# A change to a kernel

A Trainium2 kernel in Tile. Each change is traced through the code before it is run; then its result is given, and at the end why.

## The inputs

From the reference program:

~~~python
D_MODEL = 1024
BATCH = 1
SEQ = 1024
DEPTH = 1
D_MIX = 2 * D_MODEL
D_SSM = D_MIX // 2
SSM_HEAD_DIM = 64
SSM_HEADS = D_SSM // SSM_HEAD_DIM
SSM_GROUPS = 2
SSM_HEADS_PER_GROUP = SSM_HEADS // SSM_GROUPS
D_STATE = 128
D_CONV = 5
CHUNK = 128
D_XBC = D_SSM + 2 * SSM_GROUPS * D_STATE
D_ATTN = D_MIX - D_SSM
ATTN_HEADS = 8
ATTN_HEAD_DIM = D_ATTN // ATTN_HEADS // 2
ATTN_V_DIM = 2 * ATTN_HEAD_DIM
Q_BLOCK = 128
D_IN_PROJ = D_SSM + D_XBC + 2 * SSM_HEADS + 4 * D_ATTN
ALPHA = (2.0 * DEPTH) ** 0.25
BETA = (8.0 * DEPTH) ** -0.25
LN_EPS = 1e-5
RMS_EPS = 1e-5
kernel_name = "hybrid_ssd_diffattn_deepnorm_encoder"
_first_inputs = setup_inputs
_narrow_inputs = setup_inputs
~~~

The reference program's inputs, by name, type and shape:

~~~text
x: float32 [1, 1024, 1024]
ln_emb_g: float32 [1024]
ln_emb_b: float32 [1024]
w_in: float32 [1, 1024, 6688]
conv_w: float32 [1, 5, 1536]
conv_b: float32 [1, 1536]
A_log_fwd: float32 [1, 16]
A_log_bwd: float32 [1, 16]
dt_bias_fwd: float32 [1, 16]
dt_bias_bwd: float32 [1, 16]
D_skip: float32 [1, 16]
ssm_norm_g: float32 [1, 1024]
lambda_q1: float32 [1, 64]
lambda_k1: float32 [1, 64]
lambda_q2: float32 [1, 64]
lambda_k2: float32 [1, 64]
subln_g: float32 [1, 128]
w_out: float32 [1, 2048, 1024]
ln_g: float32 [1, 1024]
ln_b: float32 [1, 1024]
~~~

## The kernel

This version passes the check below. Parts that the changes do not touch are left out, as marked.

~~~python
import math
from contextlib import ExitStack
import concourse.bass as bass
import concourse.tile as tile
from concourse import mybir
from concourse.masks import make_identity
from concourse._compat import with_exitstack
F32 = mybir.dt.float32
F32R = mybir.dt.float32r
F16 = mybir.dt.float16
U32 = mybir.dt.uint32
AF = mybir.ActivationFunctionType
ALU = mybir.AluOpType
PSUM = bass.MemoryType.PSUM
DRAM = bass.MemoryType.DRAM
S = 1024
D = 1024
KB = 8
NCH = 8
NB = 52
Z0, X0, DT0 = 0, 1024, 2560
Q0, K0, V0, G0 = 2592, 3616, 4640, 5664
EPS = 1e-5
ALPHA = 2.0 ** 0.25
LANES = dict(weights=(0, 0.8), channels=(1, 1.2), steps=(2, 1.6), z_tail=(2, 0.8), conv=(3, 1), v_tail=(3, 0.4), states=(4.4, 0.8), diag=(4.125, 0.6), maps=(4.4, 0.6), gate=(4.375, 0.2), finish=(4.2, 2), scores=(4, 0.8), combine=(4.125, 0.6), values=(4.25, 0.4), fill=(9, 0.8), rows_out=(9, 0.2), y_out=(9, 3), residuals=(9, 2), project_out=(9, 2))
def col_bcast(ap, n):
    return ap.unsqueeze(len(ap.shape)).broadcast_to(list(ap.shape) + [n])
def _tiles(args):
    return [a.tensor.name for a in args if hasattr(a, "tensor")]
def _width(ap):
    n = 1
    for s in ap.shape[1:]:
        n *= s
    return n
class Loom:
    def __init__(self, tc):
        self.tc = tc
        self.free = {}
        self.ready = {}
        self.used = {}
        self.by = {}
        self.busy = {}
        self.held = set()
        self.lanes = []
        self.count = 0
# ... lines 46 to 62 left out
    def slot(self, key, start, cost):
        busy = self.busy.setdefault(key, [])
        i = len(busy)
        while i and busy[i - 1][1] > start:
            i -= 1
        while i < len(busy) and busy[i][0] - start < cost:
            start = max(start, busy[i][1])
            i += 1
        busy.insert(i, (start, start + cost))
        del busy[:-300]
        return start
    def add(self, gen, name=None):
        rank, margin = LANES[name or gen.__name__]
        self.lanes.append([0.0, rank, self.count, gen, None, margin])
        self.count += 1
# ... lines 78 to 103 left out
    def __init__(self, loom, engine, key, cost, pinned=False):
        self.loom, self.engine, self.key, self.cost, self.pinned = loom, engine, key, cost, pinned
    def __getattr__(self, op):
        f = getattr(self.engine, op)
        def call(*args, **kw):
            r = f(*args, **kw)
            if self.pinned:
                self.loom.tc.keep_in_program_order(r)
            args = list(args)
            out = kw.pop("out") if "out" in kw else args.pop(0)
            outs = [out] + ([kw.pop("accum_out")] if "accum_out" in kw else [])
            ins = [a for a in args + list(kw.values()) if hasattr(a, "shape")]
            func = next((a for a in args if isinstance(a, AF)), kw.get("op"))
            self.loom.note(self.key, self.cost(op, out, ins, func), _tiles(outs), _tiles(ins))
            return r
        return call
class Pool:
    def __init__(self, loom, pool, under=(), fifo=True):
        self.loom, self.pool, self.rings, self.fifo = loom, pool, {}, fifo
        self.base = max([0.0] + [max(loom.ready.get(t, 0.0), loom.used.get(t, 0.0))
                                 for p in under for ring in p.rings.values() for t in ring])
    def tile(self, shape, dtype, name, tag=None, bufs=1):
        t = self.pool.tile(list(shape), dtype, name=name, tag=tag or name, bufs=bufs)
        ring = self.rings.setdefault(tag or name, [])
        if len(ring) == bufs:
            last = {o: max(self.loom.ready.get(o, 0.0), self.loom.used.get(o, 0.0)) for o in ring}
            old = ring[0] if self.fifo else min(ring, key=lambda o: (o in self.loom.held, last[o]))
            ring.remove(old)
            self.loom.ready[t.name] = last[old]
        else:
            self.loom.ready[t.name] = self.base
        ring.append(t.name)
        return t
def _pe_cost(op, out, ins, func=None):
    n = _width(out)
    if op == "transpose":
        return 0.107
    if ins[0].dtype == F32R:
        return max(0.107, n * 0.000417 + 0.003)
    return max(0.214, n * 0.00167)
def _dve_cost(op, out, ins, func=None):
    n = _width(out)
    if op == "reciprocal":
        return 0.06 + n * 0.0083
    if op in ("bn_stats", "tensor_reduce"):
        return 0.06 + _width(ins[0]) * 0.00105
    fast = op in ("tensor_scalar", "tensor_copy") and ins[0].space != PSUM
    return 0.07 + n * (0.00055 if fast else 0.00105)
_table = {AF.Silu: "silu", AF.Exp: "exp", AF.Ln: "exp"}
def _act_cost(op, out, ins, func=None, state=[None]):
    cost = 0.12 + _width(out) * 0.00083
    table = _table.get(func, state[0])
    if table != state[0]:
        state[0] = table
        cost += 1.3
    return cost
def _pool_cost(op, out, ins, func=None):
    if op == "tensor_scalar":
        return 0.07 + _width(out) * 0.001
    return 0.07 + _width(out) * (0.00225 if func is not ALU.pow else 0.4)
def _dma_cost(op, out, ins, func=None):
    return 0.05 + out.shape[0] * _width(out) * 4 / 300e3
# ... lines 166 to 173 left out
):
    nc = tc.nc
    loom = Loom(tc)
    T = Engine(loom, nc.tensor, "PE", _pe_cost, pinned=True)
    V = Engine(loom, nc.vector, "DVE", _dve_cost)
    A = Engine(loom, nc.scalar, "ACT", _act_cost)
    P = Engine(loom, nc.gpsimd, "POOL", _pool_cost)
    VO = Engine(loom, nc.vector, "DVE", _dve_cost, pinned=True)
    AO = Engine(loom, nc.scalar, "ACT", _act_cost, pinned=True)
    SP = Engine(loom, nc.sync, "DMA", _dma_cost)
    x, out = x[0], out[0]
    w_in, w_out, conv_w = w_in[0], w_out[0], conv_w[0]
    def open_pool(stack, name, under=(), **kw):
        return Pool(loom, stack.enter_context(tc.tile_pool(name=name, bufs=1, **kw)), under, kw.get("space") != PSUM)
    const = open_pool(ctx, "const")
    dr = open_pool(ctx, "dr", space=DRAM)
    pm = open_pool(ctx, "pm", space=PSUM)
    px = ctx.enter_context(ExitStack())
    hp = open_pool(px, "hp", side="right")
    wp = open_pool(px, "wp", side="right")
    def bank(shape=(128, 512)):
        return pm.tile(shape, F32, name="bk", bufs=4)
    def dma(dst, src):
        SP.dma_start(dst, src)
    def transpose(dst, src, n=128):
        T.transpose(dst, src, ident[:n, :n])
    ident = const.tile([128, 128], F32, name="ident")
    make_identity(nc, ident)
    ones = const.tile([128, 128], F32, name="ones")
    P.memset(ones, 1.0)
    ones_r = const.tile([128, 128], F32R, name="ones_r")
    V.tensor_copy(ones_r, ones)
    mhalf = const.tile([128, 1], F32, name="mhalf")
    P.memset(mhalf, -0.5)
    dist = const.tile([128, 1920], F16, name="dist")
    cols = const.tile([128, 104], F32, name="cols")
    bro = const.tile([128, 80], F32, name="bro")
    neg_lam = const.tile([128, 1], F32, name="neg_lam")
    c_eg, c_eb, c_cw, c_cb, c_sg, c_sub = 0, 8, 16, 76, 88, 96
    a_log, dt_bias, d_skip = bro[:, 0:32], bro[:, 32:64], bro[:, 64:80]
    mv = [const.tile([128, 2], F32, name=f"mv{b}") for b in range(NCH)]
    rstd = [const.tile([128, 1], F32, name=f"rstd{b}") for b in range(NCH)]
    h_hi = [[hp.tile([128, 512], F32R, name=f"hh{h}_{k}") for k in range(KB)] for h in range(2)]
    h_lo = [[hp.tile([128, 512], F32R, name=f"hl{h}_{k}") for k in range(KB)] for h in range(2)]
    h_done = [0, 0]
    h_used = [0, 0]
    def stage_w(col, i, pool, bufs):
        st = pool.tile([128, 4, 128], F32, name="wst", bufs=bufs)
        return st, w_in[512 * i:512 * i + 512, col:col + 128].rearrange("(k p) n -> p k n", p=128)
    def places_w():
        return [wp.tile([128, 4, 128], F32R, name=n, bufs=4) for n in ("whi", "wlo")]
    def split_w(st, hi, lo, act=A):
        act.copy(hi, st)
        P.tensor_sub(lo, st, hi.bitcast(F32))
        return hi, lo
    class Block:
        def __init__(self, col, evac, when=None, after=None):
            self.col, self.evac, self.when, self.after = col, evac, when, after
            self.w, self.begun = [], 0
            self.pair = self.last = False
    queue = []
    def weights():
        for n in range(NB):
            yield lambda: len(queue) > n
            b = queue[n]
            if b.w:
                continue
            before = queue[n - 1]
            yield lambda: before.begun > 0
            sts = []
            for i in range(2):
                st, src = stage_w(b.col, i, wp, 2)
                yield st
                dma(st, src)
                sts.append(st)
            if not before.pair:
                yield lambda: before.begun > 1
            for st in sts:
                hi, lo = places_w()
                yield (st, hi)
                b.w.append(split_w(st, hi, lo))
    def fill():
        n = 0
        while n < NB:
            yield lambda: len(queue) > n
            blocks = [queue[n]]
            if blocks[0].pair:
                blocks.append(queue[n + 1])
            n += len(blocks)
            for b in blocks:
                if b.when is not None:
                    yield b.when
            for half in range(2):
                for b in blocks:
                    ps = bank()
                    loom.held.add(ps.name)
                    yield ps
                    for k in range(KB):
                        if h_done[half] <= k:
                            yield lambda: h_done[half] > k
                        if len(b.w) <= k // 4:
                            yield lambda: len(b.w) > k // 4
                        hi, lo = b.w[k // 4]
                        yield (hi, lo, h_hi[half][k], h_lo[half][k])
                        hi, lo = hi[:, k % 4, :], lo[:, k % 4, :]
                        T.matmul(ps, hi, h_hi[half][k], start=(k == 0), stop=False)
                        T.matmul(ps, hi, h_lo[half][k], start=False, stop=False)
                        T.matmul(ps, lo, h_hi[half][k], start=False, stop=(k == KB - 1))
                        if k == 0:
                            b.begun += 1
                        if b.last:
                            h_used[half] = k + 1
                    b.evac(half, ps)
                    loom.held.remove(ps.name)
                    if half and b.after is not None:
                        b.after()
    y_dram = [dr.tile([128, 16, 128], F32, name=f"yd{k}") for k in range(8)]
    acs_dr = [dr.tile([16, NCH, 128], F32, name=f"acs_d{d}") for d in range(2)]
    zd = [dr.tile([NCH, 128, 512], F32, name=f"zd{g}") for g in range(2)]
    g0x = px.enter_context(ExitStack())
    g0p = open_pool(g0x, "g0p", side="right")
    sx = ctx.enter_context(ExitStack())
    s_p = open_pool(sx, "s_p", space=PSUM)
    sp = open_pool(sx, "sp")
    late = {}
    def sbank(shape=(128, 512)):
        return s_p.tile(shape, F32, name="sb", bufs=4)
    sel = sp.tile([64, 32], F32, name="sel")
    V.tensor_add(sel, ident[0:64, 0:32], ident[0:64, 32:64])
    dts, acs, nacs, ef, dec, wend = [
        sp.tile([128, 2, NCH, 16], F32, name=n) for n in ("dts", "acs", "nacs", "ef", "dec", "wend")]
    an = sp.tile([128, 32], F32, name="an")
    class Group:
        def __init__(self):
            self.x_done = 0
            self.bc = {}
            self.z_done = 0
            self.fwd = 0
            self.diag = [0, 0]
            self.gate = self.started = 0
            self.prepared = False
            self.q = []
    G = [Group(), Group()]
    conv_turn = [0, 0]
    def conv_block(b, when, dst_of, after):
        hold = {}
        def evac(half, ps):
            if half == 0:
                raw = hold["raw"] = g0p.tile([128, S + 4], F32, name="raw", bufs=2)
                P.memset(raw[:, 0:2], 0.0)
                P.memset(raw[:, S + 2:S + 4], 0.0)
            A.copy(hold["raw"][:, 2 + 512 * half:514 + 512 * half], ps)
        def tap(k):
            return cols[:, c_cw + 12 * k + b:c_cw + 12 * k + b + 1]
        def conv():
            turn = conv_turn[0]
            conv_turn[0] += 1
            yield lambda: conv_turn[1] == turn
            raw, dst = hold["raw"], dst_of()
            yield raw
            VO.tensor_scalar(dst, raw[:, 0:S], tap(0), cols[:, c_cb + b:c_cb + b + 1],
                            op0=ALU.mult, op1=ALU.add)
            for k in range(1, 5):
                yield dst
                VO.scalar_tensor_tensor(dst, raw[:, k:k + S], tap(k), dst,
                                       op0=ALU.mult, op1=ALU.add)
            yield dst
            A.activation(dst, dst, AF.Silu)
            yield from after(dst)
            conv_turn[1] += 1
        queue.append(Block(X0 + 128 * b, evac, when, lambda: loom.add(conv())))
    def to_tokens(src, put):
        for half in range(2):
            pt = bank((128, 4, 128))
            yield (src, pt)
            for j in range(4):
                c = 4 * half + j
                transpose(pt[:, j, :], src[:, 128 * c:128 * c + 128])
            put(half, pt)
    def bc_block(g, name, when=None):
        def after(dst):
            G[g].bc[name] = dst
            return
            yield
        conv_block((8 if name == "b" else 10) + g, when,
                   lambda: sp.tile([128, S], F32, name=name + "_ch"), after)
    def x_block(g, j, when=None):
        gr = G[g]
        def dst():
            if j == 0:
                gr.xt = [(late["yl"] if g else g0p).tile([128, 4, 512], F32, name=f"xt{h}")
                         for h in range(2)]
            return g0p.tile([128, S], F32, name="xc")
        def after(xc):
            yield from to_tokens(
                xc, lambda half, pt: A.copy(gr.xt[half][:, :, 128 * j:128 * j + 128], pt))
            gr.x_done += 1
        conv_block(4 * g + j, when, dst, after)
    def z_block(g, j, when=None):
        def evac(half, ps):
            zr = late["sq"].tile([128, 512], F32, name="zr", bufs=2)
            A.copy(zr, ps)
            def tail():
                pt = bank((128, 4, 128))
                yield (zr, pt)
                for i in range(4):
                    transpose(pt[:, i, :], zr[:, 128 * i:128 * i + 128])
                zs = late["sq"].tile([128, 4, 128], F32, name="zs", tag="zr", bufs=2)
                A.activation(zs, pt, AF.Silu)
                dma(zd[g][4 * half:4 * half + 4, :, 128 * j:128 * j + 128].rearrange("c p n -> p c n"), zs)
                G[g].z_done += 1
            loom.add(tail(), "z_tail")
        queue.append(Block(Z0 + 512 * g + 128 * j, evac, when))
    with tc.tile_pool(name="dp", bufs=1) as dp_, tc.tile_pool(name="p0", bufs=1) as p0_:
        dp, p0 = Pool(loom, dp_), Pool(loom, p0_)
        rows = p0.tile([128, 128], F32, name="rows")
        P.memset(rows, 0.0)
        P.iota(dist, pattern=[[-1, 1920]], base=896, channel_multiplier=1,
               allow_small_or_imprecise_dtypes=True)
        up = dp.tile([128, 128], F32, name="up")
        low = dp.tile([128, 128], F32, name="low")
        up_i = sp.tile([128, 128], U32, name="up_i")
        wd = dp.tile([128, KB, 32], F32, name="wd")
        wd2 = dp.tile([128, KB, 64], F32R, name="wd2")
        dtc = dp.tile([64, S], F32, name="dtc")
        sm = [dp.tile([128, 2, NCH, 16], F32, name=f"sm{i}") for i in range(4)]
        xn = {}
        def load_x(b):
            xn[b] = p0.tile([128, D], F32, name="xb", bufs=8)
            dma(xn[b], x[128 * b:128 * b + 128, :])
        nmr = [p0.tile([128, 1], F32, name=f"nmr{b}") for b in range(NCH)]
        def row_stats(b):
            st = p0.tile([128, 2, 6], F32, name="st", bufs=4)
            for j in range(2):
                VO.bn_stats(st[:, j, :], xn[b][:, 512 * j:512 * j + 512])
            VO.bn_aggr(mv[b], st)
            ve = p0.tile([128, 1], F32, name="ve", bufs=4)
            P.tensor_scalar(ve, mv[b][:, 1:2], EPS, 1.0, op0=ALU.add, op1=ALU.mult)
            P.tensor_tensor(rstd[b], ve, mhalf, op=ALU.pow)
            P.tensor_scalar(nmr[b], mv[b][:, 0:1], rstd[b], -1.0, op0=ALU.mult, op1=ALU.mult)
        def row_norm(b, eng, t=slice(0, D)):
            if eng is VO:
                VO.tensor_scalar(xn[b][:, t], xn[b][:, t], mv[b][:, 0:1], rstd[b],
                                 op0=ALU.subtract, op1=ALU.mult)
            else:
                AO.activation(xn[b][:, t], xn[b][:, t], AF.Identity, scale=rstd[b], bias=nmr[b])
        def load_rows():
            for r, src in ((c_eg, ln_emb_g), (c_eb, ln_emb_b)):
                dma(rows[r:r + 8, :], src.rearrange("(k p) -> k p", p=128))
            for r, src in ((c_cb, conv_b[0]), (c_sg, ssm_norm_g[0]), (c_sub, subln_g[0])):
                n = src.shape[0] // 128
                dma(rows[r:r + n, :], src.rearrange("(k p) -> k p", p=128))
            dma(rows[c_cw:c_cw + 60, :], conv_w.rearrange("t (k p) -> (t k) p", p=128))
        def to_channels():
            for half in range(2):
                for kk in range(0, KB, 4):
                    pts = [sbank() for _ in range(4)]
                    for js in ((0, 1, 2), (3,)):
                        for k in range(kk, kk + 4):
                            for j in js:
                                b = 4 * half + j
                                yield (xn[b], pts[k - kk])
                                transpose(pts[k - kk][:, 128 * j:128 * j + 128],
                                          xn[b][:, 128 * k:128 * k + 128])
                            if j < 3:
                                continue
                            t = p0.tile([128, 512], F32, name="ht", bufs=4)
                            g_c, b_c = cols[:, c_eg + k:c_eg + k + 1], cols[:, c_eb + k:c_eb + k + 1]
                            hi, lo = h_hi[half][k], h_lo[half][k]
                            AO.activation(t, pts[k - kk], AF.Identity, scale=g_c, bias=b_c)
                            VO.tensor_copy(hi, t)
                            if k % 2 == 0:
                                VO.tensor_sub(lo, t, hi.bitcast(F32))
                            else:
                                P.tensor_sub(lo, t, hi.bitcast(F32))
                            h_done[half] = k + 1
                            if half == 0 and k in (1, 3):
                                b = first[k // 2]
                                b[0].w.append(split_w(b[1], *places_w(), act=AO))
                            if half == 0 and k % 2 == 1:
                                row_stats(4 + k // 2)
                                if k > 1:
                                    row_norm(3 + k // 2, AO if k == 5 else VO)
                if half == 0:
                    row_norm(7, VO)
            AO.activation(dist, dist, AF.Abs)
            AO.activation(dist, dist, AF.Copy, scale=-1.0)
        def lambdas():
            lq = dp.tile([128, 4, 64], F32, name="lq")
            for i, src in enumerate((lambda_q1, lambda_k1, lambda_q2, lambda_k2)):
                dma(lq[:, i, :], src[0].partition_broadcast(128))
            lp = dp.tile([128, 2, 64], F32, name="lp")
            ls = dp.tile([128, 2], F32, name="ls2")
            V.tensor_mul(lp[:, 0, :], lq[:, 0, :], lq[:, 1, :])
            V.tensor_mul(lp[:, 1, :], lq[:, 2, :], lq[:, 3, :])
            V.tensor_reduce(ls, lp, axis=mybir.AxisListType.X, op=ALU.add)
            A.activation(ls, ls, AF.Exp)
            V.tensor_sub(ls[:, 0:1], ls[:, 0:1], ls[:, 1:2])
            V.tensor_scalar(neg_lam, ls[:, 0:1], 0.8 - 0.6, -1.0, op0=ALU.add, op1=ALU.mult)
        def steps_lane():
            for half in range(2):
                ps = bank()
                for k in range(KB):
                    if h_done[half] <= k:
                        yield lambda: h_done[half] > k
                    yield (wd2, ps, h_hi[half][k], h_lo[half][k])
                    T.matmul(ps[0:64], wd2[:, k, :], h_hi[half][k], start=(k == 0), stop=False)
                    T.matmul(ps[0:64], wd2[:, k, :], h_lo[half][k], start=False, stop=(k == KB - 1))
                A.copy(dtc[:, 512 * half:512 * half + 512], ps[0:64])
            P.affine_select(out=up, in_=ones, pattern=[[1, 128]], compare_op=ALU.is_ge,
                            fill=0.0, base=0, channel_multiplier=-1)
            P.affine_select(out=low, in_=ones, pattern=[[-1, 128]], compare_op=ALU.is_ge,
                            fill=0.0, base=0, channel_multiplier=1)
            VO.tensor_copy(up_i, up)
            for i, src in enumerate((A_log_fwd, A_log_bwd, dt_bias_fwd, dt_bias_bwd, D_skip)):
                dma(bro[:, 16 * i:16 * i + 16], src[0].partition_broadcast(128))
            lambdas()
            pt = bank()
            yield (dtc, pt)
            for c in range(NCH):
                T.matmul(pt[:, 32 * c:32 * c + 32], dtc[:, 128 * c:128 * c + 128], sel,
                         start=True, stop=True)
            u, e, z, p = sm
            for d in range(2):
                VO.tensor_tensor(u[:, d], pt[:, 0:256].rearrange("p (c n) -> p c n", n=32)[:, :, 16 * d:16 * d + 16],
                                dt_bias[:, 16 * d:16 * d + 16].unsqueeze(1).broadcast_to([128, NCH, 16]),
                                op=ALU.add)
            VO.scalar_tensor_tensor(e, u, -1.0, u, op0=ALU.mult, op1=ALU.max)
            A.activation(e, e, AF.Exp, scale=-1.0)
            yield e
            VO.tensor_scalar(z, e, 2.0, None, op0=ALU.add)
            VO.reciprocal(z, z)
            VO.tensor_mul(e, e, z)
            VO.tensor_mul(z, e, e)
            VO.tensor_scalar(p, z, 1.0 / 17, None, op0=ALU.mult)
            for n in (15, 13, 11, 9, 7, 5, 3):
                VO.scalar_tensor_tensor(p, p, 1.0 / n, z, op0=ALU.add, op1=ALU.mult)
            VO.scalar_tensor_tensor(p, p, 1.0, e, op0=ALU.add, op1=ALU.mult)
            VO.tensor_scalar(u, u, 0.0, None, op0=ALU.max)
            VO.scalar_tensor_tensor(dts, p, 2.0, u, op0=ALU.mult, op1=ALU.add)
            A.activation(an, a_log, AF.Exp)
            VO.tensor_scalar(an, an, -1.0, None, op0=ALU.mult)
            av = sm[0]
            for d in range(2):
                VO.tensor_mul(av[:, d], dts[:, d],
                             an[:, 16 * d:16 * d + 16].unsqueeze(1).broadcast_to([128, NCH, 16]))
            pcs = bank()
            yield (av, pcs)
            T.matmul(pcs[:, 0:128], up, av[:, 0], start=True, stop=True)
            T.matmul(pcs[:, 128:256], low, av[:, 1], start=True, stop=True)
            T.matmul(pcs[:, 256:512], ones, av, start=True, stop=True)
            V.tensor_copy(acs, pcs[:, 0:256].rearrange("p (d c h) -> p d c h", d=2, c=NCH))
            tot = pcs[:, 256:512].rearrange("p (d c h) -> p d c h", d=2, c=NCH)
            V.tensor_sub(sm[1], tot, acs)
            A.activation(dec, tot, AF.Exp)
            A.activation(sm[1], sm[1], AF.Exp)
            A.activation(ef, acs, AF.Exp)
            V.tensor_mul(wend, sm[1], dts)
            V.tensor_scalar(nacs, dts, 1e-38, None, op0=ALU.max)
            A.activation(nacs, nacs, AF.Ln)
            V.tensor_sub(nacs, nacs, acs)
            pt = bank()
            yield (acs, pt)
            for d in range(2):
                transpose(pt[:, 128 * d:128 * d + 128], acs[:, d].rearrange("p c h -> p (c h)"))
            row = dp.tile([128, 2, 128], F32, name="acs_row")
            V.tensor_copy(row, pt[:, 0:256].rearrange("p (d l) -> p d l", d=2))
            for d in range(2):
                for c in range(NCH):
                    dma(acs_dr[d][:, c, :], row[16 * c:16 * c + 16, d, :])
            late["steps"] = True
        for name in ("b", "c"):
            bc_block(0, name)
        load_x(0)
        load_x(1)
        load_rows()
        load_x(2)
        load_x(3)
        dma(wd, w_in[:, DT0:DT0 + 32].rearrange("(k p) n -> p k n", p=128))
        queue[0].pair = True
        first = []
        for i in range(2):
            for b in queue[:2]:
                st, src = stage_w(b.col, i, p0, 4)
                dma(st, src)
                first.append((b, st))
        for b in range(4, 8):
            load_x(b)
        row_stats(0)
        row_stats(1)
        row_norm(0, AO)
        ptc = bank()
        transpose(ptc[:, 0:128], rows)
        row_norm(1, AO)
        row_stats(2)
        row_stats(3)
        row_norm(2, AO)
        AO.copy(cols, ptc[:, 0:104])
        row_norm(3, VO, slice(0, 512))
        row_norm(3, AO, slice(512, D))
        AO.copy(wd2[:, :, 0:32], wd)
        VO.tensor_sub(wd2[:, :, 32:64], wd, wd2[:, :, 0:32].bitcast(F32))
        for b, st in first[:2]:
            b.w.append(split_w(st, *places_w(), act=AO))
        first = first[2:]
        loom.add(to_channels(), "channels")
        loom.add(steps_lane(), "steps")
        for j in range(4):
            x_block(0, j)
        loom.add(weights())
        loom.add(fill())
        loom.run(lambda: late.get("steps"))
    yl = late["yl"] = open_pool(sx, "yl", (dp, p0))
    sq = late["sq"] = open_pool(sx, "sq", (dp, p0))
    def ssd(g):
        gr = G[g]
        hs = slice(8 * g, 8 * g + 8)
        cb = []
        env = {}
        def heads(t):
            return t.rearrange("p (h e) -> p h e", h=8)
        def states():
            yield lambda: gr.x_done == 4 and len(gr.bc) == 2
            xt, b_ch, c_ch = gr.xt, gr.bc["b"], gr.bc["c"]
            b_tok = yl.tile([128, NCH, 128], F32, name="b_tok")
            yt = env["yt"] = [yl.tile([128, 4, 512], F32, name=f"yt{h}") for h in range(2)]
            H = [yl.tile([128, 512], F32, name=f"H{d}") for d in range(2)]
            yield from to_tokens(b_ch, lambda half, pt: A.copy(b_tok[:, 4 * half:4 * half + 4, :], pt))
            dg = yl.tile([128, NCH], F32, name="dg")
            dc = yl.tile([128, NCH, 8], F32, name="dc")
            for half in range(2):
                pt = bank((128, 4, 128))
                yield (c_ch, pt)
                for j in range(4):
                    t = slice(128 * (4 * half + j), 128 * (4 * half + j) + 128)
                    T.matmul(pt[:, j, :], b_ch[:, t], c_ch[:, t], start=True, stop=True)
                m = yl.tile([128, 4, 128], F32, name="cb", bufs=2)
                A.copy(m, pt)
                cb.append(m)
                tm = sq.tile([128, 4, 128], F32, name="tmd", tag="tm", bufs=2)
                V.tensor_mul(tm, pt, ident.unsqueeze(1).broadcast_to([128, 4, 128]))
                V.tensor_reduce(dg[:, 4 * half:4 * half + 4], tm, axis=mybir.AxisListType.X, op=ALU.add)
            gr.prepared = True
            V.tensor_mul(dc, dts[:, 1, :, hs], col_bcast(dg, 8))
            V.tensor_add(dc, dc, d_skip[:, hs].unsqueeze(1).broadcast_to([128, NCH, 8]))
            def start_y(c, eng):
                eng.tensor_mul(heads(yt[c // 4][:, c % 4, :]), heads(xt[c // 4][:, c % 4, :]),
                               col_bcast(dc[:, c, :], 64))
                gr.started += 1
            for c in range(7, 3, -1):
                start_y(c, V if c % 2 else P)
            for d in (1, 0):
                order = range(NCH) if d == 0 else range(NCH - 1, -1, -1)
                for i, c in enumerate(order):
                    xc, yc = xt[c // 4][:, c % 4, :], yt[c // 4][:, c % 4, :]
                    if d == 1 and c < 4:
                        start_y(c, V if c % 2 else P)
                    if i < NCH - 1:
                        xw = sq.tile([128, 512], F32, name="xw", bufs=2)
                        V.tensor_mul(heads(xw), heads(xc), col_bcast(wend[:, d, c, hs], 64))
                    if i > 0:
                        po = sbank()
                        yield (H[d], po)
                        T.matmul(po, c_ch[:, 128 * c:128 * c + 128], H[d], start=True, stop=True)
                        efc = col_bcast(ef[:, d, c, hs], 64)
                        if i < NCH - 1:
                            P.tensor_mul(heads(H[d]), heads(H[d]), col_bcast(dec[:, d, c, hs], 64))
                        tm = sq.tile([128, 512], F32, name="tm", tag="tm", bufs=2)
                        V.tensor_mul(heads(tm), heads(po), efc)
                        P.tensor_add(yc, yc, tm)
                    if i < NCH - 1:
                        pss = sbank()
                        yield (xw, pss)
                        T.matmul(pss, b_tok[:, c, :], xw, start=True, stop=True)
                        if i == 0:
                            A.copy(H[d], pss)
                        else:
                            yield (H[d], pss)
                            V.tensor_add(H[d], H[d], pss)
                    gr.fwd += 1 - d
        order = [(1, h) for h in range(4)] + [(0, h) for h in range(8)] + [(1, h) for h in range(4, 8)]
        def maps():
            loaded = []
            def load():
                half, h = order[len(loaded)]
                t = [sq.tile([128, 4, 128], F32, name="t1", bufs=2),
                     sq.tile([128, 4, 128], F32, name="t2", bufs=3)]
                for d in range(2):
                    dma(t[d], acs_dr[d][8 * g + h:8 * g + h + 1, 4 * half:4 * half + 4, :]
                        .rearrange("o c l -> (o c) l").partition_broadcast(128))
                loaded.append(t)
            yield lambda: late.get("sq") is not None
            load()
            yield lambda: len(cb) == 2
            for n, (half, h) in enumerate(order):
                yield lambda: sum(gr.diag) + 2 > n
                if n + 1 < len(order):
                    load()
                cs = slice(4 * half, 4 * half + 4)
                hh = 8 * g + h
                t1, t2 = loaded[n]
                yield (t1, t2)
                for j in range(4):
                    A.activation(t1[:, j, :], t1[:, j, :], AF.Identity,
                                 bias=nacs[:, 0, 4 * half + j, hh:hh + 1])
                V.tensor_add(t2, t2, col_bcast(nacs[:, 1, cs, hh], 128))
                yield t1
                V.copy_predicated(t2, up_i.unsqueeze(1).broadcast_to([128, 4, 128]), t1)
                A.activation(t2, t2, AF.Exp)
                gr.q.append((half, h, t2))
        def diag():
            for _ in order:
                yield lambda: bool(gr.q)
                half, h, t2 = gr.q.pop(0)
                yield lambda: gr.started >= (4 if half else 8)
                yield t2
                V.tensor_mul(t2, t2, cb[half])
                py = bank((128, 4, 64))
                loom.held.add(py.name)
                yield (t2, py)
                for j in range(4):
                    if j:
                        yield 0.15
                    T.matmul(py[:, j, :], t2[:, j, :], gr.xt[half][:, j, 64 * h:64 * h + 64],
                             start=True, stop=True)
                yo = env["yt"][half][:, :, 64 * h:64 * h + 64]
                V.tensor_add(yo, yo, py)
                loom.held.remove(py.name)
                gr.diag[half] += 1
        def gate():
            gz = {}
            def load(c):
                gz[c] = sq.tile([128, 512], F32, name="gz", bufs=2)
                dma(gz[c], zd[g][c])
            yield lambda: gr.z_done == 8
            load(0)
            load(1)
            for c in range(NCH):
                half = c // 4
                yield lambda: gr.diag[half] == 8 and gr.fwd > c
                y = env["yt"][half][:, c % 4, :]
                ms = sq.tile([128, 1], F32, name="ms", bufs=2)
                V.tensor_mul(y, y, gz[c])
                A.activation(gz[c], y, AF.Square, accum_out=ms)
                if c + 2 < NCH:
                    load(c + 2)
                V.tensor_scalar(ms, ms, 1.0 / 512, EPS, op0=ALU.mult, op1=ALU.add)
                P.tensor_tensor(ms, ms, mhalf, op=ALU.pow)
                yield ms
                V.tensor_scalar(y, y, ms, None, op0=ALU.mult)
                pt = bank((128, 4, 128))
                yield (y, pt)
                for b in range(4):
                    transpose(pt[:, b, :], y[:, 128 * b:128 * b + 128])
                ys = sq.tile([128, 4, 128], F32, name="ys", tag="tm", bufs=2)
                V.tensor_mul(ys, pt, col_bcast(cols[:, c_sg + 4 * g:c_sg + 4 * g + 4], 128))
                dma(y_dram[c][:, 4 * g:4 * g + 4, :], ys)
                gr.gate += 1
        for lane in (states, diag, maps, gate):
            loom.add(lane())
    for j in range(4):
        z_block(0, j)
    for j in range(4):
        x_block(1, j)
    bc_block(1, "b", lambda: G[0].prepared)
    bc_block(1, "c", lambda: G[0].fwd == NCH)
    for j in range(4):
        z_block(1, j)
    ssd(0)
    loom.run(lambda: G[0].gate == NCH and G[1].x_done == 4 and len(G[1].bc) == 2)
    g0x.close()
    ex = px.enter_context(ExitStack())
    ep = open_pool(ex, "ep", (g0p,), side="right")
    state = {"open": False}
    att = {}
    def exp_table():
        tc.keep_in_program_order(nc.scalar.preload_act_table_set("natural_log_exp_and_others"))
    class Head:
        def __init__(self, h):
            self.pool = lambda: ep if h % 2 == 0 else att["op"]
            self.q, self.k, self.v, self.g = [], 0, 0, 0
            self.scored = self.summed = self.done = 0
    heads_ = [Head(h) for h in range(8)]
    def free_since(h, what, n):
        if h == 0 and what != "done":
            return None
        if h < 2:
            return lambda: state["open"]
        return lambda: getattr(heads_[h - 2], what) == n
    def proj_q(h):
        H = heads_[h]
        sc = 0.125 * 2.0 ** (h + 1)
        def evac(half, ps):
            q = H.pool().tile([128, 2, 512], F32R, name="q", bufs=2)
            for m in range(2):
                a, b = slice(64 * m, 64 * m + 64), slice(64 - 64 * m, 128 - 64 * m)
                A.activation(q[a, m, :], ps[a], AF.Copy, scale=sc)
                V.scalar_tensor_tensor(q[b, m, :], ps[a], sc, q[a, m, :].bitcast(F32),
                                       op0=ALU.mult, op1=ALU.subtract)
            H.q.append(q)
        queue.append(Block(Q0 + 128 * h, evac, free_since(h, "scored", 8)))
    def proj_k(h):
        H = heads_[h]
        def evac(half, ps):
            if half == 0:
                H.kk = H.pool().tile([128, 2, S], F32R, name="kk")
                H.kl = H.pool().tile([128, S], F32R, name="kl")
            t = slice(512 * half, 512 * half + 512)
            for m in range(2):
                a, b = slice(64 * m, 64 * m + 64), slice(64 - 64 * m, 128 - 64 * m)
                A.copy(H.kk[a, m, t], ps[a])
                V.tensor_sub(H.kl[a, t], ps[a], H.kk[a, m, t].bitcast(F32))
                dma(H.kk[b, m, t].bitcast(F32), H.kk[a, m, t].bitcast(F32))
            H.k += 1
        queue.append(Block(K0 + 128 * h, evac, free_since(h, "scored", 8)))
    def proj_v(h):
        H = heads_[h]
        def evac(half, ps):
            if half == 0:
                H.vh = H.pool().tile([128, NCH, 128], F32R, name="vh")
                H.vl = H.pool().tile([128, NCH, 128], F32R, name="vl")
            vc = (att["ap"] if h else late["sq"]).tile([128, 512], F32, name="vc", tag="zr", bufs=2)
            A.copy(vc, ps)
            def tail():
                pt = bank((128, 4, 128))
                yield (vc, pt)
                for j in range(4):
                    transpose(pt[:, j, :], vc[:, 128 * j:128 * j + 128])
                t = slice(4 * half, 4 * half + 4)
                A.copy(H.vh[:, t, :], pt)
                V.tensor_sub(H.vl[:, t, :], pt, H.vh[:, t, :].bitcast(F32))
                H.v += 1
            loom.add(tail(), "v_tail")
        queue.append(Block(V0 + 128 * h, evac, free_since(h, "summed", 4)))
    def proj_g(h):
        H = heads_[h]
        def evac(half, ps):
            if half == 0:
                H.gate = att["ap"].tile([128, S], F32, name="gate", bufs=2)
            A.copy(H.gate[:, 512 * half:512 * half + 512], ps)
            if half == 1:
                A.activation(H.gate, H.gate, AF.Silu)
                exp_table()
                H.g = 1
        queue.append(Block(G0 + 128 * h, evac, free_since(h, "done", 2)))
    def project_head(h):
        for f in (proj_q, proj_k, proj_v, proj_g):
            f(h)
# ... lines 822 to 824 left out
    sx.close()
    ap = att["ap"] = open_pool(ctx, "ap", (sp, yl, sq))
    att["op"] = ap
    a_s = open_pool(ctx, "a_s", (s_p,), space=PSUM)
    state["open"] = True
    sub8 = ap.tile([128, 1], F32, name="sub8")
# ... lines 831 to 834 left out
    def scores():
        for h, H in enumerate(heads_):
            m_h = 2.0 ** -(h + 1)
            for tb in range(8):
                yield lambda: len(H.q) > tb // 4 and H.k == 2
                yield lambda: count["s"] - count["t"] < 2
                nm = ap.tile([128, 2], F32, name="nm", bufs=2)
                ls = ap.tile([128, 2], F32, name="ls", bufs=2)
# ... lines 843 to 846 left out
                for m in range(2):
                    sc.append(a_s.tile([128, S], F32, name="sc", bufs=2))
# ... lines 849 to 855 left out
                for m in range(2):
                    p = ap.tile([128, S], F32, name=f"p{m}", bufs=2)
                    V.tensor_tensor_reduce(out=p, in0=sc[m],
                                           in1=dist[:, 896 - 128 * tb:1920 - 128 * tb],
                                           scale=-m_h, scalar=3e38, op0=ALU.add, op1=ALU.min,
                                           accum_out=nm[:, m:m + 1])
                    A.activation(p, p, AF.Exp, scale=-1.0, bias=nm[:, m:m + 1],
                                 accum_out=ls[:, m:m + 1])
                    pm_.append(p)
# ... lines 865 to 867 left out
    def combine():
        for _ in range(64):
# ... lines 870 to 872 left out
            rs = ap.tile([128, 2], F32, name="rs", bufs=2)
# ... lines 874 to 882 left out
    def values():
        for _ in range(64):
            yield lambda: bool(maps_)
            H, tb, w = maps_.pop(0)
            if tb % 2 == 0:
                wh = ap.tile([128, NCH, 256], F32R, name="wh")
                wl = ap.tile([128, NCH, 256], F32R, name="wl")
# ... lines 890 to 904 left out
            if tb % 4 == 1:
                H.o = ap.tile([128, 512], F32, name="o", bufs=2)
# ... lines 907 to 917 left out
    def finish(H, o, half):
        h = heads_.index(H)
        osq = ap.tile([128, 512], F32, name="osq")
        A.activation(osq, o, AF.Square)
        hi = ap.tile([128, 512], F32R, name="osh", tag="rt")
        lo = ap.tile([128, 512], F32R, name="osl", tag="msq")
# ... lines 924 to 929 left out
        rt = ap.tile([128, 512], F32, name="rt")
        ms = ap.tile([128, 512], F32, name="msq")
        V.tensor_scalar(ms, pms, 1.0 / 128, EPS, op0=ALU.mult, op1=ALU.add)
        A.activation(rt, ms, AF.Ln)
        A.activation(rt, rt, AF.Exp, scale=-0.5)
        yield rt
        V.tensor_mul(ms, ms, rt)
# ... lines 937 to 942 left out
        V.scalar_tensor_tensor(o, o, sub8, rt, op0=ALU.mult, op1=ALU.mult)
# ... lines 944 to 951 left out
    NE = 5
    last = heads_[7]
    def late_rows():
        for tag, shape, bufs, when in (
# ... lines 956 to 965 left out
            t = ap.tile([128] + list(shape), F32R, name="or", tag=tag, bufs=bufs)
            for i in range(shape[0] // 2):
                yield t[:, 2 * i, :], t[:, 2 * i + 1, :]
    def early_rows():
        for i in range(16):
            half, j = i // 8, i % 8
            yield lambda: h_used[half] > j
            yield tuple(hp.tile([128, 512], F32R, name=f"o{c}{i}", tag=f"h{c}{half}_{j}") for c in "hl")
    wo = [[] for _ in range(16)]
    def rows_out():
# ... lines 976 to 978 left out
        def load():
            k, n = order[len(sts)]
            sts.append(ap.tile([128, 512], F32, name="ws", bufs=3))
            dma(sts[-1], w_out[128 * k:128 * k + 128, 512 * n:512 * n + 512])
# ... lines 983 to 1000 left out
    def y_out():
        for tb, part in units:
# ... lines 1003 to 1007 left out
            for i in range(2):
                st = wp.tile([128, 4, 128], F32, name="ys", tag="wst", bufs=2)
                dma(st, y_dram[tb][:, 8 * part + 4 * i:8 * part + 4 * i + 4, :])
                hi = wp.tile([128, 4, 128], F32R, name="oyh", tag="whi", bufs=4)
                lo = wp.tile([128, 4, 128], F32R, name="oyl", tag="wlo", bufs=4)
# ... lines 1013 to 1019 left out
    def residuals():
        yield lambda: "pool" in res
        for n, src in (("g", ln_emb_g), ("b", ln_emb_b)):
            res[n] = res["pool"].tile([128, D], F32, name=n + "_e")
# ... lines 1024 to 1026 left out
        for tb in range(8):
# ... lines 1028 to 1033 left out
            nmr = ap.tile([128, 1], F32, name="nmr", bufs=2)
            V.scalar_tensor_tensor(nmr, mv[tb][:, 0:1], -1.0, rstd[tb], op0=ALU.mult, op1=ALU.mult)
            for n, t in enumerate(halves):
                if tb < NE:
                    xr.append(res["pool"].tile([128, 512], F32, name=f"xr{tb}_{n}"))
                else:
                    tag, bufs = late[2 * (tb - NE) + n]
                    xr.append(ap.tile([128, 512], F32, name="xr", tag=tag, bufs=bufs))
                dma(xr[n], x[128 * tb:128 * tb + 128, t])
                A.activation(xr[n], xr[n], AF.Identity, scale=rstd[tb], bias=nmr)
                P.tensor_mul(xr[n], xr[n], res["g"][:, t])
                P.tensor_add(xr[n], xr[n], res["b"][:, t])
            res[tb] = xr
        for n, src in (("g", ln_g[0]), ("b", ln_b[0])):
            res[n + "o"] = res["pool"].tile([128, D], F32, name=n + "_o", tag=n + "_e")
            dma(res[n + "o"], src.partition_broadcast(128))
    def norm_out(tb, xr, po, final):
        st = ap.tile([128, 2, 6], F32, name="bst", bufs=2)
        om = ap.tile([128, 4], F32, name="om", bufs=2)
# ... lines 1053 to 1061 left out
        for n, t in enumerate(halves):
# ... lines 1063 to 1067 left out
            else:
                A.activation(xr[n], xr[n], AF.Identity, scale=om[:, 2:3], bias=om[:, 3:4])
                P.tensor_mul(xr[n], xr[n], res["go"][:, t])
                P.tensor_add(xr[n], xr[n], res["bo"][:, t])
            dma(out[128 * tb:128 * tb + 128, t], xr[n])
    def project_out():
        acc = {}
        for tb, part in units:
            final = (tb, part) == units[-1]
            if tb not in acc:
                if tb > NE and part == 0:
                    yield lambda: last.scored == 8
                    t = a_s.tile([128, S], F32, name="sc", bufs=2)
# ... lines 1081 to 1119 left out
_INS = ["x", "ln_emb_g", "ln_emb_b", "w_in", "conv_w", "conv_b", "A_log_fwd", "A_log_bwd",
        "dt_bias_fwd", "dt_bias_bwd", "D_skip", "ssm_norm_g", "lambda_q1", "lambda_k1",
        "lambda_q2", "lambda_k2", "subln_g", "w_out", "ln_g", "ln_b"]
def kernel(**inputs):
# ... lines 1124 to 1128 left out
    for name in _INS:
        a = _np.ascontiguousarray(inputs[name])
        arrays[f"in_{name}_dram"] = a
        args.append(nc.dram_tensor(f"in_{name}_dram", a.shape, mybir.dt.from_np(a.dtype),
                                   kind="ExternalInput").ap())
    args.append(nc.dram_tensor("out_0_dram", (1, S, D), F32, kind="ExternalOutput").ap())
# ... lines 1135 to 1139 left out
~~~

## The check

Each version is built for the chip and then run in the instruction-level simulator with its race detector on. The run must end, and the outputs must be finite and agree with the reference within bounds. A version can fail by a data race, a semaphore race, a deadlock, NaN or inf, wrong values, a read of memory that it has not written, or a refusal by the build. The simulator fills memory that was never written with NaN and refuses most reads of bytes that still belong to an earlier tile. Tile gives a tile its slot at its first write; tiles of one tag take their slots in the order in which the code first writes them, while other ready work may be reordered; a deadlock over slots is found when the kernel is built. The race detector takes semaphore waits and drains, with what follows from them, as order. Queue order serves between TensorE's matmuls and transposes, except in the row-tile case below; on another engine it does not order a compute instruction's write after an earlier compute instruction's read, whatever the distance. It also counts as data races, when nothing orders them, two engines on one PSUM bank and 32-partition quadrant, reads included; two matmuls from different row tiles of one tiling mode into one bank and quadrant; and two Pool instructions in which different Q7 cores both read or both write the same 16 partitions, the cores being counted from each operand's start partition. A wait on an engine's compute instruction covers its earlier compute instructions. Most reads of SBUF or PSUM bytes last written under another tensor's name are refused, padding included.

## Change 1, to the kernel above

~~~diff
--- before.py
+++ after.py
@@ -673,13 +673,12 @@
                 hh = 8 * g + h
                 t1, t2 = loaded[n]
                 yield (t1, t2)
-                for j in range(4):
-                    A.activation(t1[:, j, :], t1[:, j, :], AF.Identity,
-                                 bias=nacs[:, 0, 4 * half + j, hh:hh + 1])
-                V.tensor_add(t2, t2, col_bcast(nacs[:, 1, cs, hh], 128))
-                yield t1
+                for d, t in ((0, t1), (1, t2)):
+                    for j in range(4):
+                        A.activation(t[:, j, :], t[:, j, :], AF.Exp,
+                                     bias=nacs[:, d, 4 * half + j, hh:hh + 1])
+                yield (t1, t2)
                 V.copy_predicated(t2, up_i.unsqueeze(1).broadcast_to([128, 4, 128]), t1)
-                A.activation(t2, t2, AF.Exp)
                 gr.q.append((half, h, t2))
         def diag():
             for _ in order:
~~~

### Trace

1. The diff has one hunk, in `maps()`.
 - It removes the four `A.activation(t1..., AF.Identity, bias=nacs[:, 0, ...])`, the `V.tensor_add(t2, t2, col_bcast(nacs[:, 1, cs, hh], 128))`, the `yield t1` and the later `A.activation(t2, t2, AF.Exp)`.
 - It adds eight `A.activation(t[:, j, :], t[:, j, :], AF.Exp, bias=nacs[:, d, 4 * half + j, hh:hh + 1])`, in place, on tags "t1" (bufs=2) and "t2" (bufs=3), then `yield (t1, t2)`.
 - `copy_predicated` stays and is now last. No tag, bank, DMA or shape changes. `cs` is left unused.

2. Indices. For n=0, (half, h) = (1, 0), the chunks are 4..7. For n=4, (0, 0), they are 0..3. For the last, (1, 7), they are 4..7 again. With g=1, hh reaches 15 of 16. `nacs` is [128, 2, NCH, 16], so each bias is a [128, 1] column, in bounds. Both values of d are written by `V.sub(nacs, nacs, acs)` before `late["steps"]`, and `ssd` is called after that run.

3. Are the operands legal? The Trainium skill gives ACTIVATE as `func(scale * in + bias)` with a per-partition pointer bias, on SBUF operands. t slices are [128, 128] fp32 in SBUF. In-place use is element by element. Legal.

4. Ordering and slots. t1 and t2 are written by DMA from `acs_dr`, then ACT, then DVE `copy_predicated` reads t1 and up_i and writes t2, and diag's `V.tensor_mul(t2, t2, cb[half])` follows. Every one is an access to a pool tile, which Tile tracks and gives semaphores. The removed ACT Exp was the last link from DVE to ACT; its successor is now DVE to DVE on t2, a dependency Tile also tracks. Allocation stays in `load()`, with the same `sum(gr.diag) + 2 > n` gate: t2 of n+1 needs at most three live buffers. No new cycle.

5. Is the algebra the same where it is kept? Before: Exp(select(up, acs_f + nacs_f, acs_b + nacs_b)). After: select(up, Exp(forward), Exp(backward)). `up` comes from `is_ge` with pattern +1 and channel multiplier -1, so it is 1 for l >= s, the diagonal included. Selected values agree with the old ones to rounding.

6. What do the discarded halves hold? `T.matmul(pcs[:, 0:128], up, av[:, 0])` gives acs_f[l] = sum over s <= l of av. av = dts * an, with an = -exp(A_log) < 0, so acs_f decreases. nacs = ln(max(dt, 1e-38)) - acs. For l < s the exponent is acs_f[l] - acs_f[s] + ln dt[s], where the difference is positive: the sum of |a| from l+1 to s, up to 127 steps. At l=0, s=127 it is nearly the whole chunk total. The backward direction is the mirror, positive for l > s, which lies in the half `up` overwrites.

7. Can that pass fp32's limit, about 88.7? An average |a| of 0.7 to 0.75 per step suffices, allowing for ln dt. For example exp(A_log)=8 with dt=0.1 gives about 101, less 2.3 for the logarithm: Exp yields inf. With exp(A_log)=1 and dt=0.7, the total is about 89, at the edge. The draw of A_log and dt_bias is not printed, so the magnitude is not provable, but 32 head-directions times 8 chunks are tried, and the largest decides. The old order never met this: after selection every exponent was a non-positive sum plus ln dt.

8. Does the select remove the inf? `copy_predicated` overwrites t2 only where l >= s, and the kept t2 entries have l < s, where the backward exponent is safe. So inf need not reach `tensor_mul` or the matmul, and outputs may stay finite. The inf is nevertheless produced by the Exp instruction into t1 and t2, on the way.

9. Table set: Exp alone is now used here, where Identity and Exp were. Cost only; `late["steps"]` ran Exp and Ln already.

10. Weighing: no race, slot, bounds or build fault was found, and the kept numbers agree. The remaining fault is overflow of the unselected triangle of Exp, depending on decay strength. Forecast: inf arises in t1 or t2 on the way; if decays are mild, the change passes, with the riskiest access, the masked copy, closed by `copy_predicated`.

Verdict before the run: it produces NaN or inf (chance of passing: 33 in 100).

### Result

The version produced NaN or inf.

~~~text
NonfiniteError: dt.float32@t2_1558_set:[[512, 128], [1, 128]]_acted has 3294 nonfinite elements, 20.10498046875%
~~~

## Trying a fix

Steps 6 and 7 found it: the backward Exp into one `t2` slice overflows in the discarded triangle, 3294 of 128 x 128 elements, 20.10498%. Exponents need a bound before Exp; `min` with the column's own `acs` changes only discarded entries, beyond rounding, in both directions.

~~~diff
--- before.py
+++ after.py
@@ -675,4 +675,7 @@
                 yield (t1, t2)
                 for d, t in ((0, t1), (1, t2)):
+                    V.tensor_tensor(t, t, col_bcast(acs[:, d, cs, hh], 128), op=ALU.min)
+                yield (t1, t2)
+                for d, t in ((0, t1), (1, t2)):
                     for j in range(4):
                         A.activation(t[:, j, :], t[:, j, :], AF.Exp,
~~~

Where an entry is kept, the row's `acs` is already no greater than the column's, so `min` leaves it. Elsewhere the exponent becomes about ln dt and Exp stays finite. `acs` lives in `sp` and has the shape and layout of `nacs`; no tile or bank is added. The remaining risk is the altered order of lanes from two more Vector instructions and one yield, or a second fault hidden behind the overflow; both look small. Chance of passing: 88 in 100.

The patched version passed the check.

The run confirms that the patched version, not run on a chip, ends with finite, agreeing outputs. The patch cures the fault: discarded exponents stop near ln dt before Exp. It keeps the separate Exp of each direction, with its bias, ahead of the select, but two Vector `min` operations now stand where the change had removed one `tensor_add`, and Exp waits for them. The message named only `t2`, so the forward `min` is not proven by itself.

## Why change 1 failed

An Exp placed before a select must stay finite over the whole square, discarded entries included. The rule comes from the code's arithmetic and the check's demand for finite values. Before the change the select stood ahead of `A.activation(t2, t2, AF.Exp)`, so only decaying exponents reached it.

On a chip an inf in `t2` would lie where `up_i` is 1 and be overwritten, and one in `t1` where it is not copied, so the outputs would likely be right; this was not run.

The trace in hindsight. The forecast was right. Step 6 decided it, finding the unselected half growing with the gap, and step 7 set the bound that 127 steps can pass.

Step 2 misquotes the code: "V.sub(nacs, nacs, acs)" is `V.tensor_sub(nacs, nacs, acs)`. No conclusion depends on it.

Step 7 left the size of the decays open because the draw of A_log and dt_bias is not printed; the result settles that for the backward direction. Whether any forward slice in `t1` overflowed stays unknown, since the patched version bounds both directions at once. Step 8's remark that the outputs may stay finite was not tested, because the check stopped at the Exp.

To carry over. When an Exp is moved ahead of a mask or select, work out the sign and largest size of the exponent in the entries the mask used to discard; the check flags inf there even if the select later drops it.
